# A change to a kernel

A Trainium2 kernel in raw Bass. Each change is traced through the code before it is run; then its result is given, and at the end why.

## The inputs

From the reference program:

~~~python
D_MODEL = 1024
BATCH = 1
SEQ = 512
DEPTH = 1
CHUNK = 64
Q_BLOCK = 128
MIX_WIDTH = D_MODEL
CONV_CH = MIX_WIDTH // 2
CONV_K = 31
N_HEADS = 8
V_HEAD_DIM = (MIX_WIDTH - CONV_CH) // N_HEADS
QK_NOPE_DIM = 64
QK_ROPE_DIM = 32
QK_HEAD_DIM = QK_NOPE_DIM + QK_ROPE_DIM
Q_LORA_RANK = D_MODEL // 4
KV_LORA_RANK = D_MODEL // 8
ROPE_THETA = 10000.0
IN_WIDTH = 2 * CONV_CH + Q_LORA_RANK + KV_LORA_RANK + QK_ROPE_DIM
N_GROUPS = 4
EXPERTS_PER_GROUP = 8
N_EXPERTS = N_GROUPS * EXPERTS_PER_GROUP
TOP_K = 2
D_EXPERT = D_MODEL // 4
EPS = 1e-6
DEPTH_2 = 2
HEAD_DIM = 64
SWA_Q_HEADS = 8
SWA_KV_HEADS = 2
SWA_G = SWA_Q_HEADS // SWA_KV_HEADS
DSA_Q_HEADS = 8
DSA_KV_HEADS = 1
DSA_G = DSA_Q_HEADS // DSA_KV_HEADS
IDX_HEADS = 8
IDX_DIM = 32
TOPK_MAX = 256
WINDOW = 128
BLOCK = 128
PLE_DIM = 256
MIX_WIDTH_2 = (SWA_Q_HEADS + DSA_Q_HEADS) * HEAD_DIM
D_FF = -(-(8 * D_MODEL) // (3 * 256)) * 256
DN_ALPHA = (2 * DEPTH_2) ** 0.25
DN_BETA = (8 * DEPTH_2) ** -0.25
NEG = -1e30
def setup_inputs(seed=0):
    out = dict(first_inputs(seed))
    for name, value in second_inputs(seed + 1).items():
        if name != "x":
            out[name + "_2"] = value
    return out
def setup_inputs(seed=0):
    import zlib
    import numpy as np
    out = dict(_drawn_inputs(seed))
    spreads = {}
    factors = {'b_ada': 4.89,
     'norm_mix': 8.0,
     'conv_b': 8.0,
     'conv_ln_g': 8.0,
     'conv_ln_b': 8.0,
     'q_a_norm': 8.0,
     'kv_a_norm': 8.0,
     'q_norm': 8.0,
     'k_norm': 8.0,
     'norm_ffn': 7.461,
     'b_group': 64.0,
     'b_expert': 8.0,
     'attn_sinks_2': 8.0,
     'idx_k_g_2': 64.0,
     'idx_k_b_2': 64.0}
    for name, (base, spread) in spreads.items():
        noise = np.random.default_rng([zlib.crc32(name.encode()), seed]).standard_normal(out[name].shape)
        drawn = base * np.exp(spread * noise) if base else spread * noise
        out[name] = __import__('jax').numpy.asarray(drawn.astype(out[name].dtype))
    for name, factor in factors.items():
        out[name] = (out[name] * factor).astype(out[name].dtype)
    return out
~~~

## The kernel

This version passes the check below. Parts that the changes do not touch are left out, as marked.

~~~python
from contextlib import ExitStack
import numpy as np
import concourse.bass as bass
from concourse import mybir
P = 128
F32, F32R, BF16, I32 = mybir.dt.float32, mybir.dt.float32r, mybir.dt.bfloat16, mybir.dt.int32
ALU = mybir.AluOpType
ACT = mybir.ActivationFunctionType
AX = mybir.AxisListType.X
S, D = 512, 1024
T, C8 = S // P, D // P
CONV, TAPS = 512, 31
MC = CONV // P
PAD = TAPS - 1
NH, NOPE, ROPE, VD = 8, 64, 32, 64
# ... lines 16 to 21 left out
NE = NG * EPG
FE = D // 4
EPS, LN_EPS = 1e-6, 1e-5
NEG = -1e30
HD = 64
# ... lines 27 to 34 left out
GU, DN = C8 * 2 * FE, 2 * D
# ... lines 36 to 45 left out
GU_SLOT = [2, 3, 0, 1, 4, 5, 6] + [[2, 3, 0, 1, 4][n % 5] for n in range(NE - 7)]
DN_SLOT = [0, 1, 2, 3, 4] + [n % 4 for n in range(NE - 5)]
# ... lines 48 to 85 left out
    def __init__(self, before=None):
        self.before = before or [0] * 8
# ... lines 88 to 98 left out
        self.eng, self.sem, self.n = eng, sem, 0
# ... lines 100 to 132 left out
        for half in range(2):
# ... lines 134 to 158 left out
        for half in range(t == 0, 2):
            b.take(("mix", t, half))
    for kind, t in ROUTE_ORDER:
        for half in range(2 if kind == "h2T" else 1):
# ... lines 163 to 166 left out
def plan_layer(before):
    b = Banks(before)
    for t in range(T):
        for half in range(2):
# ... lines 171 to 212 left out
    for t in range(T):
        for half in range(2):
            b.take(("mix", t, half))
    for t in range(T - 2):
        for half in range(2):
# ... lines 218 to 221 left out
        for half in range(2):
# ... lines 223 to 227 left out
        for half in range(2):
            b.take(("pg", t, half))
    for t in range(T):
        for half in range(2):
            b.take(("dn", t, half), bank=2 * t + half)
    return b
def split_product(pe, ps, x, w, start, stop):
    xh, xl = x
    wh, wl = w
    pe.matmul(ps, xh, wh, start=start, stop=False)
    pe.matmul(ps, xh, wl, start=False, stop=False)
    return pe.matmul(ps, xl, wh, start=False, stop=stop)
def build(nc, i, out, stop=None):
    ctx = ExitStack()
    with ctx:
        arena = ctx.enter_context(nc.sbuf_tensor("arena", [P, ARENA], F32))
        origin = nc.sbuf_base - 4 * ARENA
        def part(name, off, *shape, dt=F32R):
            ap = nc.alloc_sbuf_tensor_at(name, [P, int(np.prod(shape))], dt, offset=origin + 4 * off)[:]
            if len(shape) == 2:
                return ap.rearrange("p (a b) -> p a b", a=shape[0])
            if len(shape) == 3:
                return ap.rearrange("p (a b c) -> p a b c", a=shape[0], b=shape[1])
            return ap
        def at(off, *shape, dt=F32):
            n = int(np.prod(shape))
            ap = arena[:, off:off + n]
            if dt == BF16:
                ap = arena[:, off:off + n // 2].bitcast(BF16)
            elif dt == I32:
                ap = ap.bitcast(I32)
            if len(shape) == 2:
                return ap.rearrange("p (a b) -> p a b", a=shape[0])
            if len(shape) == 3:
                return ap.rearrange("p (a b c) -> p a b c", a=shape[0], b=shape[1])
            if len(shape) == 4:
                return ap.rearrange("p (a b c d) -> p a b c d", a=shape[0], b=shape[1], c=shape[2])
            return ap
        cursor = [0]
        def new(*shape, dt=F32):
            o = cursor[0]
            n = int(np.prod(shape))
            cursor[0] += (n + 1) // 2 if dt == BF16 else n
            cursor[0] += cursor[0] % 2
            return at(o, *shape, dt=dt)
        def sem(name):
            return ctx.enter_context(nc.semaphore(name))
# ... lines 275 to 291 left out
        first_small = cursor[0]
        c_in = new(C8)
        c_silu = new(C8)
        columns = cursor[0]
# ... lines 296 to 298 left out
        conv_b = new(MC)
        cln_g = new(MC)
        cln_b = new(MC)
# ... lines 302 to 305 left out
        conv_w = new(MC, TAPS)
        rows = cursor[0]
# ... lines 308 to 322 left out
        end_small, cursor[0] = cursor[0], first_small
# ... lines 324 to 337 left out
        assert cursor[0] <= end_small
        cursor[0] = end_small
        gate_a = new(D)
        gate_f = new(D)
        cursor[0] += -cursor[0] % 8
        X = new(T, D)
        H = new(T, D)
        HT = new(C8, S)
        base = cursor[0]
        rt0 = base
        ada_ring = at(base, C8, 1024)
        ada_h = at(cursor[0] - C8 * S - T * D, C8, 1024)
        ada_ht = at(cursor[0] - C8 * S, C8, 512)
# ... lines 351 to 357 stand in the diff
        KT = at(off + NH * S, NH, S)
        V = at(off + 2 * NH * S, T, NH * VD)
        mod_row1 = at(off + NH * S + 2048, 2048)
        gate_part1 = at(off + 2 * NH * S + T * NH * VD, 2, 512)
        off += C8 * IN1
        w_q = at(off, 2, NH * QK)
        off += 2 * NH * QK
        w_kv = at(off, NH * (NOPE + VD))
        off += NH * (NOPE + VD)
        off += C8 * (NG + NE)
# ... lines 368 to 373 stand in the diff
        tap_rows = at(off, CONV)
        latT = at(off + T * LAT, 3, S)
        Pr = at(off, 3, S)
        PT = at(off + 3 * S, 3, S)
# ... lines 378 to 390 left out
        square_junk = [K.rearrange("p t h d -> p (t h d)")[:, t * D:(t + 1) * D] for t in range(3)] + [at(off, D)]
        off += 2048
        assert off <= ARENA, off
        H0 = cursor[0] - C8 * S - T * D
# ... lines 395 to 401 stand in the diff
        off = base + 5 * GU + 5 * DN
        rows_at = [off, off + D, H0 + T * D + 2 * D, H0 + T * D + 3 * D, off + 2 * D]
        G = [at(o, D) for o in rows_at]
        XT = [at(o, C8, P) for o in rows_at]
# ... lines 406 to 458 left out
        offB = base
# ... lines 460 to 475 left out
        pg_hi = part("w_pg_hi", offB, C8, D)
# ... lines 477 to 481 left out
        gu_lo = [part("gate_up_lo0", offB + C8 * rest, 2, C8, P), part("gate_up_lo1", H0, 2, C8, P)]
        HT_hi = part("ht_hi", H0 + T * D, C8, S)
        a_hi = [part(f"product_hi{n}", H0 + 2 * D + n * S, S) for n in range(2)]
        a_lo = [part(f"product_lo{n}", H0 + 3 * D + n * S, S) for n in range(2)]
        o = offB + C8 * IN2
        w_o2 = part("w_o_whole", o, C8, D, dt=F32)
        w_o2_lo = part("w_o_lo", o, C8, D)
        w_o2_hi = {**{m: part(f"w_o_hi{m}", offB + 9 * D + (m - 4) * D, D) for m in OUT_FIRST},
                   **{m: part(f"w_o_hi{m}", H0 + (m + 2) % 4 * D, D) for m in OUT_LAST}}
        assert 9 * D >= o_turned + 7 * S and 13 * D <= C8 * IN2
        gu_hi = [part(f"gate_up_hi{n}", o + 4 * D + n * 2 * D, 2, C8, P) for n in range(2)]
        dn_hi1, dn_lo1 = part("down_hi1", o + 4 * D, D), part("down_lo1", o + 5 * D, D)
# ... lines 494 to 497 left out
        gu = [part(f"gate_up_whole{n}", o + n * 2 * D, 2, C8, P, dt=F32) for n in range(2)]
        o += C8 * D
        PJ = at(o, T, IN2)
        HT_lo = part("ht_lo", o, C8, S)
        SF = at(o + C8 * S, 2, S)
        o += T * IN2
        w_pg = part("w_pg_whole", o, C8, D, dt=F32)
        pg_lo = part("w_pg_lo", o, C8, D)
        w_dn = part("down_whole", o, DN_SLOTS, D, dt=F32)
        dn_hi = [part("down_hi0", o + DN_SLOTS * D, D), dn_hi1]
        dn_lo = [part("down_lo0", o + (DN_SLOTS + 1) * D, D), dn_lo1]
# ... lines 509 to 516 left out
        O2 = part("heads", H0, 2, 4, S, dt=F32)
# ... lines 518 to 535 left out
            def read(self, eng, key, i=0):
                n, u = self.b.where[key]
                eng.wait_ge(bank_full[n], self.b.before[n] + u + 1 + i * self.b.uses[n])
                return bank[n]
            def free(self, ins, key):
                ins.then_inc(bank_free[self.b.where[key][0]], 1)
# ... lines 542 to 548 left out
        u1 = Use(b1)
# ... lines 550 to 562 left out
        s_win = sem("w_in_w_out_loaded")
        s_wq = sem("w_q_w_kv_w_route_loaded")
        s_const = sem("constants")
        s_apart = sem("apart")
# ... lines 567 to 570 left out
        s_xhat = sem("x_normalised_x1_normalised")
        s_mod = sem("mod_done")
        s_conv = sem("conv_taps_done")
        s_cent = sem("conv_centred")
# ... lines 575 to 580 stand in the diff
        s_latn = sem("latents_normalised")
        s_hss = sem("head_sums")
        s_hstd = sem("head_std")
        s_rot = sem("heads_rotated")
# ... lines 585 to 669 left out
        def apart(eng):
            eng.sem_inc(s_apart, 1)
# ... lines 672 to 698 left out
        def _(sp):
# ... lines 700 to 707 left out
            sp.dma_start(w_in, i["w_in"][0].rearrange("(p c) n -> p c n", c=C8)).then_inc(s_win, 16)
# ... lines 709 to 721 left out
            sp.dma_start(w_out[:, 0:4], i["w_out"][0, 0:512].rearrange("(m p) n -> p m n", p=P)).then_inc(s_win, 16)
            sp.dma_start(w_out[:, 4:8], i["w_out"][0, 512:1024].rearrange("(m p) n -> p m n", p=P)).then_inc(s_win, 16)
            def load_last_gate_up(s):
                for done, cs in ((s_first, slice(0, C8 // 2)), (s_gu[s], slice(C8 // 2, C8))):
                    for k, w in enumerate(("w_gate_e", "w_up_e")):
                        sp.dma_start(ring[s][:, k, cs], i[w][0][NE - 1].rearrange("(p c) n -> p c n", c=C8)[:, cs]).then_inc(done, 16)
            def load_gate_up(e, s):
                for k, w in enumerate(("w_gate_e", "w_up_e")):
                    sp.dma_start(ring[s][:, k], i[w][0][bass.ds(e, 1)].rearrange("a (p c) n -> (a p) c n", c=C8)).then_inc(s_gu[s], 16)
            def load_down(e, s):
                sp.dma_start(ring_d[s], i["w_down_e"][0][bass.ds(e, 1)].rearrange("a (p c) n -> (a p) c n", c=2)).then_inc(s_dn[s], 16)
# ... lines 733 to 742 stand in the diff
            def save_tokens(t):
                sp.wait_ge(s_xhat, T + t + 1)
                sp.dma_start(token_rows[t * P:(t + 1) * P], H[:, t]).then_inc(s_saved, 16)
            save_x(0)
            save_x(1)
            save_tokens(0)
# ... lines 749 to 759 stand in the diff
            sp.wait_ge(s_saved, 16 * T)
            u1.read(sp, ("logit", T - 1, 0))
            load_gate_up(5, GU_SLOT[5])
            sp.wait_ge(s_xsaved, 16 * T)
            load_gate_up(6, GU_SLOT[6])
            for p in range(EPAIRS - 2):
                sp.wait_ge(m_gu, p + 1)
                for e in range(NE):
                    if loads(GU_SLOT, e)[2] == p:
                        if e == NE - 1:
                            load_last_gate_up(GU_SLOT[e])
                        else:
                            load_gate_up(e, GU_SLOT[e])
                sp.wait_ge(m_y, p + 1)
                for e in range(NE):
                    if loads(DN_SLOT, e)[2] == p:
                        load_down(e, DN_SLOT[e])
                if p == EXTRA_AT - 3:
                    sp.wait_ge(s_extra, 1)
                    extras = sp.value_load(n_extra[0:1, 0:1], min_val=1, max_val=EXTRAS)
                    with sp.Fori(0, extras) as x:
                        e = sp.value_load(extra_i[0:1, bass.ds(x, 1)], min_val=0, max_val=NE - 1)
                        sp.wait_ge(m_extra, step(x - 1, 9))
                        load_gate_up(e, GU_EXTRA)
                        load_down(e, DN_EXTRA)
# ... lines 785 to 798 left out
            for l in range(LAYERS):
                def of(name):
                    return i[name][l:l + 1]
                if l:
                    sp.wait_ge(b_free, l + 1)
                    apart(sp)
# ... lines 805 to 809 left out
                apart(sp)
# ... lines 811 to 813 left out
                apart(sp)
                sp.dma_start(w_o2, of("w_o_2").rearrange("a (m p) n -> (a p) m n", p=P)).then_inc(d_o2, 16)
                u2.read(sp, TURNED[-1], l)
                apart(sp)
# ... lines 818 to 820 left out
                apart(sp)
                sp.dma_start(p_in, of("p_2").rearrange("l b (t p) n -> (l b p) t n", p=P)).then_inc(d_pp, 16)
                sp.dma_start(w_pg, of("w_pg_2").rearrange("a (p c) n -> (a p) c n", c=C8)).then_inc(d_pg, 16)
                u2.read(sp, ("mix", 0, 0), l)
                apart(sp)
                sp.dma_start(w_pp, of("w_pp_2").rearrange("a (c p) n -> (a p) c n", p=P)).then_inc(d_pp, 16)
                u2.read(sp, ("mix", T - 1, 1), l)
                apart(sp)
# ... lines 829 to 835 left out
                apart(sp)
# ... lines 837 to 839 left out
                apart(sp)
                for f in range(FC):
                    if f >= DN_SLOTS:
                        y_dlo.wait(sp, l, f - DN_SLOTS + 1)
                        apart(sp)
# ... lines 845 to 853 left out
        def _(pool):
# ... lines 855 to 867 left out
            own.mark(pool.affine_select(ident, ident, [[-1, P]], ALU.not_equal, 1.0, base=0, channel_multiplier=1))
            own.mark(pool.affine_select(before_me, before_me, [[1, P]], ALU.is_gt, 0.0, base=0, channel_multiplier=-1))
            own.mark(pool.memset(chunk_mask[0:CHUNK, CHUNK:P], NEG))
            own.mark(pool.affine_select(own_mask, own_mask, [[-1, P]], ALU.is_ge, NEG, base=0, channel_multiplier=1))
            own.mark(pool.affine_select(prev_mask, prev_mask, [[1, P]], ALU.is_gt, NEG, base=0, channel_multiplier=-1))
# ... lines 873 to 877 left out
            pool.wait_ge(s_win, 16)
# ... lines 879 to 892 left out
            own.mark(pool.iota(ramp, [[-1, NE]], base=NE, channel_multiplier=0, allow_small_or_imprecise_dtypes=True))
            own.mark(pool.iota(slot0, [[HALF, NE]], base=0, channel_multiplier=0, allow_small_or_imprecise_dtypes=True))
            own.mark(pool.iota(row_ids, [[1, 2], [2 * P, T]], base=-ABSENT, channel_multiplier=2, allow_small_or_imprecise_dtypes=True))
            own.mark(pool.iota(token, [[0, 2], [P, T]], base=-ABSENT, channel_multiplier=1, allow_small_or_imprecise_dtypes=True))
            own.mark(pool.iota(column, [[1, P]], base=0, channel_multiplier=0, allow_small_or_imprecise_dtypes=True))
            own.mark(pool.iota(column_h, [[1, P]], base=0, channel_multiplier=0, allow_small_or_imprecise_dtypes=True))
            own.mark(pool.iota(slot_h, [[HALF, NE]], base=0, channel_multiplier=0, allow_small_or_imprecise_dtypes=True))
# ... lines 900 to 923 left out
            apart(pool)
            for p in range(EPAIRS):
                if p + ROWS < EPAIRS:
                    gather(p + ROWS)
                if p == EXTRA_AT - 2:
                    pool.wait_ge(s_extra, 2)
                    apart(pool)
# ... lines 931 to 933 left out
                if p == EXTRA_AT - 1:
                    extras = pool.value_load(n_extra[0:1, 0:1], min_val=1, max_val=EXTRAS)
                    with pool.Fori(0, extras) as x:
# ... lines 937 to 941 left out
                        apart(pool)
# ... lines 943 to 949 left out
            def rstd_of(t, ready, done):
                ready()
                apart(pool)
                own.link(pool.tensor_scalar(lrs[:, t:t + 1], bag[:, t, 1:2], LN_EPS, None, ALU.add))
                done(pool.tensor_tensor(lrs[:, t:t + 1], lrs[:, t:t + 1], half_neg[:, 0:1], ALU.pow))
            def input_rstd(t, l):
                pool.wait_ge(s_var, l * T + t + 1)
                apart(pool)
                own.link(pool.tensor_scalar(lrs[:, t:t + 1], bag[:, t, 1:2], 1.0 / D, LN_EPS, ALU.mult, ALU.add))
                pool.tensor_tensor(lrs[:, t:t + 1], lrs[:, t:t + 1], half_neg[:, 0:1], ALU.pow).then_inc(s_lnr, 1)
            with pool.Fori(0, LAYERS) as l:
# ... lines 961 to 964 left out
                apart(pool)
# ... lines 966 to 968 left out
                def rotate(src, dst, heads, t0, t1):
                    nt = t1 - t0
                    r = [rt[:, k, 256:256 + nt * heads * 32].rearrange("p (t h d) -> p t h d", t=nt, h=heads) for k in range(4)]
                    c, s_ = (x[:, t0:t1].unsqueeze(2).broadcast_to([P, nt, heads, 32]) for x in (c32, s32))
# ... lines 973 to 976 left out
                    for d in dst:
                        for k, op, lo in ((0, ALU.subtract, 0), (2, ALU.add, 32)):
# ... lines 979 to 987 left out
                for t in range(T):
                    u2.evacuated(pool, ("in", t, 1), l)
                    apart(pool)
                    rotate(qa, [qa], 8, t, t + 1)
                u2.all_evacuated(pool, [("in", t, 2) for t in range(T)], l)
                apart(pool)
# ... lines 994 to 996 left out
                for t in range(T):
                    u2.evacuated(pool, ("in", t, 3), l)
                    apart(pool)
                    rotate(qb, [qb], 8, t, t + 1)
                u2.all_evacuated(pool, [("in", t, 4) for t in range(T)], l)
                apart(pool)
# ... lines 1003 to 1010 left out
        def _(act):
            own = Chain(act, link_act)
            act.wait_ge(s_c, 16)
            act.activation(c_silu, c_in, ACT.Silu).then_inc(s_silu, 1)
# ... lines 1015 to 1021 left out
            for j in range(4):
                ps = u1.read(act, ("ada", j))
                u1.free(act.copy(mod_row0[:, j * 512:(j + 1) * 512], ps[:]), ("ada", j))
            act.wait_ge(s_mod, 1)
            for c in range(0, C8, 2):
                ps = u1.read(act, ("hT", c))
                u1.free(act.activation(HT[:, c], ps[:], ACT.Identity, bias=mod[:, 0, c:c + 1],
                                       scale=mod[:, 1, c:c + 1]), ("hT", c))
            for m in range(MC):
# ... lines 1031 to 1034 left out
            for j in (4, 5):
                ps = u1.read(act, ("ada", j))
                u1.free(act.copy(gate_part0[:, j - 4], ps[:]), ("ada", j))
            for t in range(T):
                ps = u1.read(act, ("lat", t))
                u1.free(act.copy(LATB[:, t], ps[:, 0:LAT]), ("lat", t))
# ... lines 1041 to 1046 left out
            def mod_part(j):
                ps = u1.read(act, ("ada", j))
                u1.free(act.copy(mod_row1[:, (j - 6) * 512:(j - 5) * 512], ps[:]), ("ada", j))
            mod_part(8)
            mod_part(9)
            for t in range(T):
                for half in range(2):
                    hs = slice(4 * half, 4 * half + 4)
                    ps = u1.read(act, ("q", t, half))
                    u1.free(act.copy(Q[:, t, hs], ps[:, 0:384].rearrange("p (h d) -> p h d", d=QK)), ("q", t, half))
                    ps = u1.read(act, ("kv", t, half))
                    kv = ps[:].rearrange("p (h d) -> p h d", d=NOPE + VD)
                    own.mark(act.copy(K[:, t, hs, 0:NOPE], kv[:, :, 0:NOPE]))
                    u1.free(act.copy(V[:, t, 256 * half:256 * half + 256].rearrange("p (h d) -> p h d", d=VD),
# ... lines 1061 to 1063 left out
            for j in (10, 11):
                ps = u1.read(act, ("ada", j))
                u1.free(act.copy(gate_part1[:, j - 10], ps[:]), ("ada", j))
            act.wait_ge(s_hss, 1)
            act.activation(hr, hss, ACT.Sqrt).then_inc(s_hstd, 1)
            for h in range(NH):
                ps = u1.read(act, ("qT", h))
                u1.free(act.copy(QT[0:QK, h], ps[0:QK, :]), ("qT", h))
            for h in range(1, NH, 2):
                ps = u1.read(act, ("kT", h))
                u1.free(act.copy(KT[0:QK, h], ps[0:QK, :]), ("kT", h))
            def take_pt(n):
# ... lines 1076 to 1079 left out
                u1.free(act.copy(PT[:, n % 3, 0:(t + 1) * P], ps[:, 0:(t + 1) * P]), ("pT", t, h))
            n = 0
            for t in range(T):
                for h in range(NH):
                    w = (t + 1) * P
                    if n >= 3:
                        take_pt(n - 3)
                    act.wait_ge(s_negmax, n + 1)
                    ps = u1.read(act, ("s", t, h))
                    ins = act.activation(Pr[:, n % 3, 0:w], ps[:, 0:w], ACT.Exp, bias=nmx[:, t, h:h + 1],
# ... lines 1090 to 1100 stand in the diff
                    act.wait_ge(s_csum, m - 1)
                act.activation(stat[:, m % 2], DW[:, m], ACT.Square).then_inc(s_csq, 1)
            ps = u1.read(act, ("var",))
# ... lines 1104 to 1110 stand in the diff
            for t in range(T):
                ps = u1.read(act, ("h2T", t, 0))
                for c in range(C8 // 2):
                    ins = act.activation(HT[:, c, t * P:(t + 1) * P], ps[:, c * P:(c + 1) * P], ACT.Identity,
                                         bias=mod[:, 2, c:c + 1], scale=mod[:, 3, c:c + 1])
# ... lines 1116 to 1120 left out
            def silu(b):
                return act.activation(SG[:, b], bank[b][:, 0:FE], ACT.Silu)
            def copy_at(b):
                return act.copy(AT[:, b], bank[2 + b][:, 0:2 * P].rearrange("p (c m) -> p c m", c=2))
            def modulate(b):
                for c in range(C8 // 2):
                    ins = act.activation(XT[b][:, c], bank[6 + c // 4][:, c % 4 * P:(c % 4 + 1) * P], ACT.Identity,
                                         bias=mod[:, 2, c:c + 1], scale=mod[:, 3, c:c + 1])
# ... lines 1129 to 1165 left out
            def squares(t, l):
# ... lines 1167 to 1169 left out
                act.activation(square_out[:, t % 2], X[:, t], ACT.Square, bias=bag[:, t, 0:1], accum_out=bag[:, t, 1:2]).then_inc(s_var, 1)
            for l in range(LAYERS):
                own.restart()
                def take_in(t, j):
                    a, b = IN_CUTS[j]
                    ps = u2.read(act, ("in", t, j), l)
                    u2.free(act.copy(PJ[:, t, a:b], ps[:, 0:b - a]), ("in", t, j))
                def take_turned(key, dst):
                    ps = u2.read(act, key, l)
                    u2.free(act.copy(dst, ps[:]), key)
                def take_tile(kind, t):
                    for half in range(2):
                        ps = u2.read(act, (kind, t, half), l)
                        u2.free(act.copy(HT[:, 4 * half:4 * half + 4, t * P:(t + 1) * P], ps[:].rearrange("p (c m) -> p c m", c=4)),
                                (kind, t, half))
                def split_x1(t):
                    for half in range(2):
                        ps = u2.read(act, ("x1T", t, half), l)
                        y_xhi.inc(act.copy(HT_hi[:, 4 * half:4 * half + 4, t * P:(t + 1) * P], ps[:].rearrange("p (c m) -> p c m", c=4)))
                def gate_up_high(it, s):
# ... lines 1190 to 1192 left out
                    act.copy(gu_hi[s], gu[s]).then_inc(f_hi, 1)
                def ff_silu(it, s):
# ... lines 1195 to 1197 left out
                    act.activation(SF[:, s], bank[2 * s][:], ACT.Silu).then_inc(f_s, 1)
                def down_high(f):
# ... lines 1200 to 1202 left out
                    act.copy(dn_hi[f % 2], w_dn[:, f % DN_SLOTS])
                    act.wait_ge(f_a, l * FC + f + 1 + CREDIT)
                    y_dhi.inc(act.copy(a_hi[f % 2], aT[:, f]))
# ... lines 1206 to 1240 left out
                def take_pt(p):
                    w = width(2 * p) * (3 - parts(p))
                    for k in range(parts(p)):
# ... lines 1244 to 1246 left out
                        u2.free(act.copy(PT2[:, SLOT[p, k], 0:w], ps[:, 0:w]), ("pT", p, k))
                def out_high(m):
                    act.wait_ge(d_o2, 16 * (l + 1))
                    y_ghi.inc(act.copy(w_o2_hi[m], w_o2[:, m]))
                def take_sums(g):
# ... lines 1252 to 1254 left out
                    u2.free(act.copy(SUMS2[:, g % 2], ps[:]), ("sums", g))
                def heads_high(g):
                    kind, t, _ = UNITS[8 * g]
                    u2.evacuated(act, ("o", kind, t), l)
                    ms, ts = slice(0, 4) if kind == "a" else slice(4, 8), slice(t * P, (t + 1) * P)
                    y_ghi.inc(act.copy(HT_hi[:, ms, ts], O2[:, 0 if kind == "a" else 1, :, ts]))
                for i in range(PAIRS):
# ... lines 1262 to 1275 left out
                    for n in (2 * i, 2 * i + 1):
                        h = UNITS[n][2]
                        ps = u2.read(act, ("s", kind, t, h), l)
                        u2.free(act.activation(Pr2[:, n % 4, 0:w], ps[:, 0:w], ACT.Exp, bias=nmx2[:, kk, t, h:h + 1],
                                               scale=HD ** -0.5, accum_out=ls2[:, kk, t, h:h + 1]), ("s", kind, t, h))
# ... lines 1281 to 1299 left out
                apart(act)
                for c in range(C8):
                    y_ghi.inc(act.copy(pg_hi[:, c], w_pg[:, c]))
# ... lines 1303 to 1321 left out
                apart(act)
# ... lines 1323 to 1338 left out
        def _(dve):
# ... lines 1340 to 1348 left out
            def angles(cos, sin, blk, f0, n):
# ... lines 1350 to 1354 left out
                for part in TWO_PI:
                    own.link(dve.scalar_tensor_tensor(sin, cos, -part, sin, ALU.mult, ALU.add))
# ... lines 1357 to 1366 left out
            u1.free(dve.tensor_copy(conv_w, ps[:, 0:MC * 32].rearrange("p (m k) -> p m k", m=MC)[:, :, 0:TAPS]), ("taps",))
# ... lines 1368 to 1384 left out
            for c in range(1, C8, 2):
                ps = u1.read(dve, ("hT", c))
                u1.free(dve.tensor_scalar(HT[:, c], ps[:], mod[:, 1, c:c + 1], mod[:, 0, c:c + 1],
                                          ALU.mult, ALU.add), ("hT", c))
            def conv(m, k):
                if k == 0:
                    u1.evacuated(dve, ("val", m))
                    own.mark(dve.tensor_scalar(DW[:, m], U[:, m, 0:S], conv_w[:, m, 0:1], conv_b[:, m:m + 1], ALU.mult, ALU.add))
                    return
                own.settle()
                ins = dve.scalar_tensor_tensor(DW[:, m], U[:, m, k:k + S], conv_w[:, m, k:k + 1], DW[:, m], ALU.mult, ALU.add)
# ... lines 1396 to 1399 left out
            for m in range(MC):
# ... lines 1401 to 1415 left out
            for k in range(EARLY_TAPS[MC], HEAD_TAPS):
# ... lines 1417 to 1432 left out
            for n, B in enumerate((Q, K)):
# ... lines 1434 to 1450 left out
                own.mark(dve.tensor_tensor(x1, r[0], r[1], ALU.subtract))
# ... lines 1452 to 1475 left out
            for n in range(T * NH + 3):
                if n < T * NH:
                    row_max(n)
                for _ in range((0, 1, 2, 2)[min(n // NH, T - 1)]):
                    if k < MC * TAPS:
                        conv(k // TAPS, k % TAPS)
                        k += 1
# ... lines 1483 to 1497 stand in the diff
                for half in range(2):
                    cs = slice(512 * half, 512 * half + 512)
                    ps = u1.read(dve, ("mix", t, half))
                    u1.free(dve.tensor_tensor(xtmp[:, half], ps[:], gate_a[:, cs], ALU.mult), ("mix", t, half))
                for half in range(2):
                    cs = slice(512 * half, 512 * half + 512)
                    u1.evacuated(dve, ("mix", t, half))
                    ins = dve.tensor_tensor(X[:, t, cs], X[:, t, cs], xtmp[:, half], ALU.add)
# ... lines 1506 to 1513 left out
            def modulated(t):
                ps = u1.read(dve, ("h2T", t, 1))
                for c in range(C8 // 2, C8):
                    ins = dve.tensor_scalar(HT[:, c, t * P:(t + 1) * P], ps[:, (c - 4) * P:(c - 3) * P], mod[:, 3, c:c + 1], mod[:, 2, c:c + 1],
# ... lines 1518 to 1535 left out
            u1.evacuated(dve, ("mix", T - 1, 1))
# ... lines 1537 to 1547 left out
            dve.tensor_tensor(gexp, GL, wide(ered[:, :, 0], NG), ALU.subtract).then_inc(s_gdiff, 1)
# ... lines 1549 to 1558 left out
            dve.tensor_tensor(ered[:, :, 4], ered[:, :, 2], ered[:, :, 1], ALU.subtract).then_inc(s_ediff, 1)
# ... lines 1560 to 1609 left out
            def gate_rows(b, n=4):
                for half in range(2):
                    cs = slice(512 * half, 512 * half + 512)
                    ins = dve.tensor_tensor(Y[:, b, cs], bank[n + half][:], gate_f[:, cs], ALU.mult)
                return ins
            def count_extras():
# ... lines 1616 to 1626 left out
                own.mark(dve.tensor_tensor(extra_e, pre[k], cnt, ALU.subtract))
# ... lines 1628 to 1630 left out
            def name_extras():
# ... lines 1632 to 1635 left out
                own.link(dve.tensor_tensor(here, here, begun, ALU.subtract))
# ... lines 1637 to 1710 left out
            def scale(t, l, scratch, shift):
# ... lines 1712 to 1731 left out
            with dve.Fori(0, LAYERS) as l:
# ... lines 1733 to 1845 left out
                def heads_low(j):
                    y_ghi.wait(dve, l, HIGH["heads", 6 if j in OUT_FIRST else 7])
# ... lines 1848 to 1879 left out
                def split_x1(t):
                    for half in range(2):
# ... lines 1882 to 1884 left out
                        u2.free(dve.tensor_tensor(HT_lo[place], ps[:].rearrange("p (c m) -> p c m", c=4), HT_hi[place].bitcast(F32), ALU.subtract),
                                ("x1T", t, half))
                def gate_up_low(it, s):
                    dve.wait_ge(f_hi, l * FC + it * 2 + s + 1 + CREDIT)
                    dve.tensor_tensor(gu_lo[s], gu[s], gu_hi[s].bitcast(F32), ALU.subtract).then_inc(f_lo, 1)
# ... lines 1890 to 1894 left out
                def down_low(f):
                    y_dhi.wait(dve, l, f + 1)
                    dve.tensor_tensor(dn_lo[f % 2], w_dn[:, f % DN_SLOTS], dn_hi[f % 2].bitcast(F32), ALU.subtract)
                    y_dlo.inc(dve.tensor_tensor(a_lo[f % 2], aT[:, f], a_hi[f % 2].bitcast(F32), ALU.subtract))
                dve.wait_ge(d_ln1, 32 * (l + 1))
                for t in range(T):
                    for half in range(2):
                        cs = slice(512 * half, 512 * half + 512)
                        ps = u2.read(dve, ("mix", t, half), l)
                        u2.free(dve.scalar_tensor_tensor(X[:, t, cs], X[:, t, cs], ALPHA, ps[:], ALU.mult, ALU.add), ("mix", t, half))
                    u2.all_evacuated(dve, [("mix", t, half) for half in range(2)], l)
# ... lines 1906 to 1913 left out
                for t in range(T):
                    for half in range(2):
                        u2.evacuated(dve, ("pg", t, half), l)
                        cs = slice(512 * half, 512 * half + 512)
                        y_ple.inc(dve.tensor_tensor(PLB[:, t, cs], PLB[:, t, cs], SF[:, n % 2], ALU.mult))
# ... lines 1919 to 1939 left out
                for t in range(T):
                    for half in range(2):
                        cs = slice(512 * half, 512 * half + 512)
                        ps = u2.read(dve, ("dn", t, half), l)
                        u2.free(dve.scalar_tensor_tensor(X[:, t, cs], X[:, t, cs], 1.0, ps[:], ALU.mult, ALU.add,
# ... lines 1945 to 1947 left out
                    if t:
                        scale(t - 1, l + 1, centred[(t - 1) % 2], lnB)
                    centre(t, l + 1, centred[t % 2], lnG)
                scale(T - 1, l + 1, centred[(T - 1) % 2], lnB)
        @block.tensor
        def _(pe):
            def ada(j):
# ... lines 1955 to 1957 left out
                cols = slice(512 * (j % 2), 512 * (j % 2) + 512) if w.shape[-1] > 512 else slice(0, 512)
# ... lines 1959 to 1984 left out
            for m in range(MC):
# ... lines 1986 to 1993 left out
            pe.wait_ge(s_win, 16)
            for m in range(MC):
                for kind, c0 in (("val", 0), ("gate", CONV)):
                    ps = u1.begin(pe, (kind, m))
                    for c in range(C8):
                        ins = pe.matmul(ps[:], w_in[:, c, c0 + m * P:c0 + (m + 1) * P], HT[:, c], start=c == 0, stop=c == C8 - 1)
# ... lines 2000 to 2002 left out
            for t in range(T):
                ps = u1.begin(pe, ("lat", t))
                for c in range(C8):
                    ins = pe.matmul(ps[:, 0:LAT], HT[:, c, t * P:(t + 1) * P], w_in[:, c, 2 * CONV:], start=c == 0, stop=c == C8 - 1)
# ... lines 2007 to 2015 left out
            for t in range(T):
                ts = slice(t * P, (t + 1) * P)
                for half in range(2):
                    ps = u1.begin(pe, ("q", t, half))
                    for c in range(2):
                        ins = pe.matmul(ps[:, 0:384], latT[:, c, ts], w_q[:, c, 384 * half:384 * half + 384], start=c == 0, stop=c == 1)
                    u1.full(ins, ("q", t, half))
                    ps = u1.begin(pe, ("kv", t, half))
                    u1.full(pe.matmul(ps[:], latT[:, 2, ts], w_kv[:, 512 * half:512 * half + 512], start=True, stop=True), ("kv", t, half))
# ... lines 2025 to 2065 left out
            for j in range(4):
                for t in range(T):
                    u1.evacuated(pe, ("o", t))
                turn(("oT", j), [O[:, t, j * P:(j + 1) * P] for t in range(T)])
            ps = u1.begin(pe, ("mean",))
            pe.wait_ge(s_conv, MC)
# ... lines 2072 to 2087 stand in the diff
            mix(0, 0, heads)
            ps = u1.begin(pe, ("var",))
            for m in range(MC):
                pe.wait_ge(s_csq, m + 1)
                ins = pe.matmul(ps[:], ones, stat[:, m % 2], start=m == 0, stop=m == MC - 1)
# ... lines 2093 to 2107 stand in the diff
                    pe.wait_ge(s_xhat, T + t + 1)
                    for half in range(2):
                        turn((kind, t, half), [H[:, t, c::C8] for c in range(4 * half, 4 * half + 4)])
                else:
# ... lines 2112 to 2114 left out
                    for c in range(C8):
                        ins = pe.matmul(ps[:, 0:NG + NE], HT[:, c, t * P:(t + 1) * P], w_route[:, c], start=c == 0, stop=c == C8 - 1)
# ... lines 2117 to 2134 left out
            def half_rows(h):
                return slice(HALF * h, HALF * h + HALF)
# ... lines 2137 to 2144 left out
            def gate_up(p):
# ... lines 2146 to 2149 left out
                for e in (2 * p, 2 * p + 1):
                    s, n, _ = loads(GU_SLOT, e)
# ... lines 2152 to 2155 left out
                for c in range(C8):
                    if p == EPAIRS - 1 and c == C8 // 2:
                        pe.wait_ge(s_gu[s], 32 * n)
                    for h in range(2):
                        ins = pe.matmul(bank[b][half_rows(h)], XT[p % ROWS][:, c, half_rows(h)], ring[GU_SLOT[2 * p + h]][:, :, c], start=c == 0, stop=c == C8 - 1)
# ... lines 2161 to 2173 left out
            def down(p):
# ... lines 2175 to 2180 left out
                for e in (2 * p, 2 * p + 1):
                    s, n, _ = loads(DN_SLOT, e)
                    pe.wait_ge(s_dn[s], 16 * n)
                for half in range(2):
                    for c in range(2):
                        for h in range(2):
                            ins = pe.matmul(bank[down_bank(p) + half][half_rows(h)], AT[:, b, c, half_rows(h)],
                                            ring_d[DN_SLOT[2 * p + h]][:, c, 512 * half:512 * half + 512], start=c == 0, stop=c == 1)
# ... lines 2189 to 2235 left out
            with pe.Fori(0, LAYERS) as l:
# ... lines 2237 to 2244 left out
                def project(t, j):
# ... lines 2246 to 2248 left out
                    for c in range(C8):
                        ins = pe.matmul(ps[:, 0:b - a], HT[:, c, t * P:(t + 1) * P], w_in2[j][:, c], start=c == 0, stop=c == C8 - 1)
# ... lines 2251 to 2372 left out
                def mix(t, half, ms):
                    key = ("mix", t, half)
                    ps = u2.begin(pe, key, l) if ms[0] == OUT_FIRST[0] else bank[b2.where[key][0]]
                    ts, cs = slice(t * P, (t + 1) * P), slice(512 * half, 512 * half + 512)
                    for m in ms:
                        ins = split_product(pe, ps[:], (HT_hi[:, m, ts], HT_lo[:, m, ts]), (w_o2_hi[m][:, cs], w_o2_lo[:, m, cs]),
                                            m == OUT_FIRST[0], m == OUT_LAST[-1])
                    if ms is OUT_LAST:
                        u2.full(ins, key)
# ... lines 2382 to 2410 left out
                for t in range(T):
                    for half in range(2):
                        ps = u2.begin(pe, ("pg", t, half), l)
                        for c in range(C8):
                            ts, cs = slice(t * P, (t + 1) * P), slice(512 * half, 512 * half + 512)
# ... lines 2416 to 2432 left out
                for f in range(FC):
                    y_dlo.wait(pe, l, f + 1)
                    for t in range(T):
                        for half in range(2):
                            key = ("dn", t, half)
                            ps = u2.begin(pe, key, l) if f == 0 else bank[b2.where[key][0]]
                            ts, cs = slice(t * P, (t + 1) * P), slice(512 * half, 512 * half + 512)
# ... lines 2440 to 2458 left out
    ins = {k: nc.dram_tensor(k, a.shape, mybir.dt.from_np(a.dtype), kind="ExternalInput").ap() for k, a in arrays.items()}
# ... lines 2460 to 2462 left out
~~~

## The check

Each version is built for the chip and then run in the instruction-level simulator with its race detector on. The run must end, and the outputs must be finite and agree with the reference within bounds. A version can fail by a data race, a semaphore race, a deadlock, NaN or inf, wrong values, a read of memory that it has not written, or a refusal by the build. The simulator fills memory that was never written with NaN and refuses most reads of bytes that still belong to an earlier tile. The race detector takes semaphore waits and drains, with what follows from them, as order. Queue order serves between TensorE's matmuls and transposes, except in the row-tile case below; on another engine it does not order a compute instruction's write after an earlier compute instruction's read, whatever the distance. It also counts as data races, when nothing orders them, two engines on one PSUM bank and 32-partition quadrant, reads included; two matmuls from different row tiles of one tiling mode into one bank and quadrant; and two Pool instructions in which different Q7 cores both read or both write the same 16 partitions, the cores being counted from each operand's start partition. A wait on an engine's compute instruction covers its earlier compute instructions. Most reads of SBUF or PSUM bytes last written under another tensor's name are refused, padding included.

## Change 1, to the kernel above

~~~diff
--- before.py
+++ after.py
@@ -351,7 +351,6 @@
         ada_qk = at(base + 8192 + 2048, C8, 512)
         ADA = {0: (ada_ring, 0, 1), 1: (ada_ring, 0, 1), 2: (ada_h, 1, 1), 3: (ada_h, 1, 1), 4: (ada_ring, 0, 2), 5: (ada_ring, 0, 2),
                8: (ada_ring, 0, 3), 9: (ada_ring, 0, 3), 10: (ada_ring, 0, 4), 11: (ada_ring, 0, 4), 6: (ada_ht, 2, 1), 7: (ada_qk, 3, 1)}
-        w_out = at(base, C8, D)
         off = base + 8192
         w_in = at(off, C8, IN1)
         QT = at(off, NH, S)
@@ -368,6 +367,7 @@
         U = at(off, MC, PAD + S)
         off += MC * (PAD + S)
         DW = at(off, MC, S)
+        conv_whole = part("conv_whole", off, MC, S, dt=F32)
         mod_row0 = at(off, 2048)
         off += MC * S
         LATB = at(off, T, LAT)
@@ -395,7 +395,11 @@
         Q = at(H0, T, NH, QK)
         rope_t = KT.rearrange("p h n -> p (h n)")[:, 0:4 * T * NH * 16].rearrange("p (k n) -> p k n", k=4)
         O = at(H0, T, NH * VD)
-        mixT = HT
+        w_out = part("w_out_whole", base, C8, D, dt=F32)
+        w_out_lo = part("w_out_low", base, C8, D)
+        w_out_hi = part("w_out_high", base + 2 * GU, C8, D)
+        mix_hi = part("mixed_high", cursor[0] - C8 * S, C8, S)
+        mix_lo = part("mixed_low", base + 4 * GU, C8, S)
         ring = [*(at(base + n * GU, 2, C8, FE) for n in range(4)), at(base + 4 * GU + 4 * DN, 2, C8, FE), at(H0 + 2 * D, 2, C8, FE), at(H0 - T * D, 2, C8, FE)]
         ring_d = [*(at(base + 4 * GU + n * DN, 2, D) for n in range(4)), at(base + 5 * GU + 4 * DN, 2, D)]
         Yin = at(base + 4 * GU + 4 * DN, T, 2, D)
@@ -575,6 +579,9 @@
         s_csq = sem("conv_squared")
         s_cnorm = sem("conv_normalised")
         s_yconv = sem("conv_out")
+        s_wohi = sem("w_out_high_parts")
+        s_mhi = sem("mix_high_parts")
+        s_mlow = sem("mix_low_parts")
         s_angle = sem("angles")
         s_latss = sem("latent_sums")
         s_latr = sem("latent_rstd")
@@ -733,10 +740,7 @@
             u1.read(sp, ("oT", 0))
             sp.dma_start(w_route[:, :, 0:NG], i["w_group"][0].rearrange("(p c) n -> p c n", c=C8)).then_inc(s_wq, 16)
             sp.dma_start(w_route[:, :, NG:], i["w_expert"][0].rearrange("(p c) n -> p c n", c=C8)).then_inc(s_wq, 16)
-            for e in range(2):
-                load_gate_up(e, GU_SLOT[e])
-            for e in (0, 1, 4):
-                load_down(e, DN_SLOT[e])
+            load_down(4, DN_SLOT[4])
             def save_x(t):
                 sp.wait_ge(s_x1, t + 1)
                 sp.dma_start(x_rows[t * P:(t + 1) * P], X[:, t]).then_inc(s_xsaved, 16)
@@ -749,11 +753,15 @@
             save_x(2)
             save_tokens(1)
             u1.read(sp, ("mix", T - 1, 1))
-            load_gate_up(2, GU_SLOT[2])
-            load_gate_up(3, GU_SLOT[3])
+            load_gate_up(0, GU_SLOT[0])
+            load_gate_up(1, GU_SLOT[1])
             save_x(3)
             save_tokens(2)
             save_tokens(3)
+            for e in range(2):
+                load_down(e, DN_SLOT[e])
+            for e in range(2, 4):
+                load_gate_up(e, GU_SLOT[e])
             for e in range(2, 4):
                 load_down(e, DN_SLOT[e])
             load_gate_up(4, GU_SLOT[4])
@@ -1090,11 +1098,17 @@
                                          scale=hr[:, 0, t, h:h + 1], accum_out=lsum[:, t, h:h + 1])
                     u1.free(ins, ("s", t, h))
                     n += 1
+            u1.read(act, ("s", T - 1, NH - 1))
+            act.wait_ge(s_win, 16 + 32)
+            apart(act)
             for n in range(T * NH - 3, T * NH):
                 take_pt(n)
+                act.copy(w_out_hi[:, MC + n - T * NH + 3], w_out[:, MC + n - T * NH + 3]).then_inc(s_wohi, 1)
             for j in range(4):
                 ps = u1.read(act, ("oT", j))
-                u1.free(act.copy(mixT[:, 4 + j], ps[:]), ("oT", j))
+                act.copy(mix_hi[:, 4 + j], ps[:]).then_inc(s_mhi, 1)
+            for m in (C8 - 1, *range(MC)):
+                act.copy(w_out_hi[:, m], w_out[:, m]).then_inc(s_wohi, 1)
             for m in range(MC):
                 act.wait_ge(s_cent, m + 1)
                 if m >= 2:
@@ -1104,7 +1118,9 @@
             u1.free(act.activation(stat[:, 0], ps[:], ACT.Sqrt, bias=eps_col[:, 0:1], scale=1.0 / CONV), ("var",))
             for m in range(MC):
                 act.wait_ge(s_cnorm, m + 1)
-                act.activation(mixT[:, m], DW[:, m], ACT.Silu, bias=cln_b[:, m:m + 1], scale=cln_g[:, m:m + 1]).then_inc(s_yconv, 1)
+                act.activation(conv_whole[:, m], DW[:, m], ACT.Silu, bias=cln_b[:, m:m + 1], scale=cln_g[:, m:m + 1]).then_inc(s_yconv, 1)
+                act.wait_ge(s_yconv, m + 1)
+                act.copy(mix_hi[:, m], conv_whole[:, m]).then_inc(s_mhi, 1)
             for t in range(T):
                 act.wait_ge(s_x1, t + 1)
                 act.activation(H[:, t], X[:, t], ACT.Square, accum_out=ss[:, t:t + 1]).then_inc(s_ss, 1)
@@ -1483,15 +1499,31 @@
                 if n >= 4 and (n - 3) % NH == 0:
                     take_o((n - 3) // NH - 1)
             take_o(T - 1)
+            def w_out_low(k):
+                dve.wait_ge(s_wohi, k + 1)
+                m = (MC + k) % C8
+                dve.tensor_tensor(w_out_lo[:, m], w_out[:, m], w_out_hi[:, m].bitcast(F32), ALU.subtract).then_inc(s_mlow, 1)
+            for k in range(3):
+                w_out_low(k)
+            for j in range(4):
+                ps = u1.read(dve, ("oT", j))
+                dve.wait_ge(s_mhi, j + 1)
+                u1.free(dve.tensor_tensor(mix_lo[:, 4 + j], ps[:], mix_hi[:, 4 + j].bitcast(F32), ALU.subtract), ("oT", j))
+            w_out_low(3)
             ps = u1.read(dve, ("mean",))
             for m in range(MC):
                 dve.scalar_tensor_tensor(DW[:, m], ps[:], -1.0 / CONV, DW[:, m], ALU.mult, ALU.add).then_inc(s_cent, 1)
             dve.wait_ge(s_cent, MC)
             u1.free(dve.memset(mx[:, 0, 0:1], 0.0), ("mean",))
+            for k in range(4, C8):
+                w_out_low(k)
             u1.evacuated(dve, ("var",))
             own.link(dve.reciprocal(stat[:, 1], stat[:, 0]))
             for m in range(MC):
                 dve.tensor_tensor(DW[:, m], DW[:, m], stat[:, 1], ALU.mult).then_inc(s_cnorm, 1)
+            for m in range(MC):
+                dve.wait_ge(s_mhi, 4 + m + 1)
+                dve.tensor_tensor(mix_lo[:, m], conv_whole[:, m], mix_hi[:, m].bitcast(F32), ALU.subtract).then_inc(s_mlow, 1)
             def x1(t):
                 if t:
                     dve.wait_ge(s_x1, t)
@@ -2072,16 +2104,15 @@
             for m in range(MC):
                 ins = pe.matmul(ps[:], ones, DW[:, m], start=m == 0, stop=m == MC - 1)
             u1.full(ins, ("mean",))
-            pe.wait_ge(s_win, 16 + 32)
             for j in range(4):
                 u1.evacuated(pe, ("oT", j))
             def mix(t, half, ms):
                 ps = u1.begin(pe, ("mix", t, half)) if ms[0] else bank[u1.b.where[("mix", t, half)][0]]
+                ts, cs = slice(t * P, (t + 1) * P), slice(512 * half, 512 * half + 512)
                 for m in ms:
-                    if m == 0:
-                        pe.wait_ge(s_yconv, MC)
-                    ins = pe.matmul(ps[:], mixT[:, m, t * P:(t + 1) * P], w_out[:, m, 512 * half:512 * half + 512],
-                                    start=m == MC, stop=m == MC - 1)
+                    pe.wait_ge(s_mlow, m - MC + 1 if m >= MC else C8 + MC)
+                    ins = split_product(pe, ps[:], (mix_hi[:, m, ts], mix_lo[:, m, ts]), (w_out_hi[:, m, cs], w_out_lo[:, m, cs]),
+                                        m == MC, m == MC - 1)
                 if m == MC - 1:
                     u1.full(ins, ("mix", t, half))
             heads, convs = range(MC, C8), range(MC)
@@ -2093,15 +2124,13 @@
                 if m < MC - 1:
                     ins.then_inc(s_csum, 1)
             u1.full(ins, ("var",))
-            mix(0, 1, heads)
-            mix(1, 0, heads)
-            for half in range(2):
-                mix(0, half, convs)
-            mix(1, 0, convs)
-            mix(1, 1, [*heads, *convs])
-            for t in range(2, T):
-                for half in range(2):
-                    mix(t, half, [*heads, *convs])
+            places = [(t, half) for t in range(T) for half in range(2)]
+            for t, half in places[1:6]:
+                mix(t, half, heads)
+            for t, half in places[:6]:
+                mix(t, half, convs)
+            for t, half in places[6:]:
+                mix(t, half, [*heads, *convs])
             pe.wait_ge(s_wq, 32 + 32)
             for kind, t in ROUTE_ORDER:
                 if kind == "h2T":
~~~

### Trace

1. Hunks in order.
- Layout: `w_out` leaves the arena. `conv_whole` is laid over `DW`. `w_out_whole` and `w_out_low` share `base`; `w_out_high` is at `base + 2*GU`, `mixed_high` on `HT`, `mixed_low` at `base + 4*GU`.
- Semaphores: `s_wohi`, `s_mhi`, `s_mlow` are added.
- Of the expert loads, only `load_down(4)` stays right after ("oT", 0). Gate/up loads for experts 0 to 3 and down loads 0 and 1 come after ("mix", 3, 1).
- ScalarE: a wait for `s_win` 48, eight `w_out_hi` copies, `mix_hi` copies, and Silu into `conv_whole`.
- VectorE: eight `w_out_low`, and `mix_lo` for heads and convs; it now frees the oT banks.
- TensorE: split products, and six mix groups open before the conv half.

2. Addresses in words past `base`. `GU` = 8*2*256 = 4096, `DN` = 2048, `IN1` = 1440.
- `w_out` and `w_out_lo`: 0..8192. `w_out_hi`: 8192..16384. `mix_lo`: 16384..20480.
- `QT`: 8192..12288. `KT`: 12288..16384. `V`: 16384..18432. `gate_part1`: 18432..19456. `w_in` ends at 19712, and `w_q` follows.
- `mix_hi` starts at `cursor[0] - C8*S`, exactly `HT`, since `base = cursor[0]` follows `HT`.

3. Does `w_out_hi` overwrite live scores operands? Before its first copy ScalarE does `u1.read(act, ("s", T - 1, NH - 1))`. That wait is on the last scores matmul and covers earlier TensorE reads of `QT` and `KT`. `mod_row1` and `ada_qk` lie under `QT`/`KT` and had to be dead before those were filled. The remaining pT and o work uses `PT` and `V`, outside 8192..16384. No overlap with a live read remains.

4. Does `mix_lo` overwrite `V` or `gate_part1` too early? Head rows 4..7 are at 18432..20480, each written after `u1.read(dve, ("oT", j))`. The old SP queue loaded down slots 0 and 1 over these same bytes after waiting only for ("oT", 0), which establishes that every older access is ordered before that transpose. VectorE's wait inherits the order. Rows 0..3 over `V` come later still.

5. Which chunk does each `s_wohi` count mean? ScalarE copies m = 4, 5, 6 for n = 29, 30, 31, then `(C8 - 1, *range(MC))` gives 7, 0, 1, 2, 3. VectorE uses `m = (MC + k) % C8`: k=0 gives 4, k=3 gives 7, k=4 gives 0, k=7 gives 3. With `wait_ge(s_wohi, k + 1)` the chunks match.

6. Is the in-place low part legal? VectorE reads `w_out[:, m]` and writes `w_out_lo[:, m]` at identical bytes, element for element. ScalarE's read of that chunk finished by the `s_wohi` wait. No later instruction reads `w_out` chunk m under `w_out_whole`. TensorE reads `w_out_low`, the last name written, and `w_out_high`, written by ScalarE. Every new TensorE operand is written as F32R by a compute engine. Each subtract has at most one PSUM input.

7. The oT banks. ScalarE reads the bank and increments `s_mhi`; VectorE waits `s_mhi >= j + 1` before reading the same bank, so no two engines are on it together. The old free by ScalarE is gone, and VectorE frees once. TensorE's `u1.evacuated(pe, ("oT", j))` therefore covers both `mix_hi` and `mix_lo` for heads.

8. `s_mlow` counts. VectorE gives 3, then 4 after the four head lows, then 8 after k=4..7, then 12 after four conv lows. TensorE waits 1, 2, 3, 4 for m = 4..7 and `C8 + MC` = 12 for convs. Late groups ask for 1..4 after 12 was seen, which passes. All increments come from VectorE in order, so no rival increment can meet a wait.

9. Conv half. `act.activation(conv_whole[:, m], DW[:, m], Silu)` is in place. `act.wait_ge(s_yconv, m + 1)` orders the copy that reads it. VectorE waits `s_mhi` at 5, 6, 7, 8, after four head increments. TensorE's reads of `DW` for the mean precede VectorE's centring, and ScalarE's squares lead through var and `s_cnorm` back to the Silu. No later printed read uses `DW`, so the name change harms nothing.

10. Can this lock? ScalarE takes PT 29..31 with chunk copies between; each needs only `s_win` 48. The `w_out` loads precede SP's oT wait in its queue. What gates those loads is in lines left out. VectorE reaches `w_out_low(0)` after `take_o(3)`, which needs those PT copies but not VectorE's low parts. `w_out_low(3)` needs the fourth copy, after four `mix_hi` copies that need only full oT banks. TensorE's mean needs finished conv taps, and mix(0,0,heads) needs `s_mlow` 4. VectorE reaches 4 before waiting for mean. Then var needs squares, which follow copies 4..8. No cycle appears.

11. Six open mix groups: are their banks distinct? Begin order is (0,0), var, (0,1), (1,0), (1,1), (2,0), (2,1), (3,0), (3,1), from (0,1) on still the order of `plan_first`'s printed mix loop. The body of `take` is left out. With rotation over eight banks, (0,0) to (2,1) plus var use seven banks and (3,0) the eighth; (3,1) returns to (0,0)'s, full by then and freed by x1(0). Each group starts at m == 4 on its first product and stops at m == 3; `ms[0]` is 4 or 0, so begin happens once.

12. SP loads after the change. Slots 2, 3 (8192..16384), down slots 0, 1 (16384..20480) and slots 0, 1 (0..8192) all follow `u1.read(sp, ("mix", T - 1, 1))`, the last mix product. Removing the earlier loads removes the only writes that would hit the new tiles. `load_down(4)` writes 28672..30720, beyond `mix_lo` and with unchanged timing. `HT` is rewritten only after h2T transposes, which TensorE issues after all mixes.

13. Three more semaphores are taken. The Trainium skill's overview gives 256 per core; the total in use is not printed, so no refusal follows.

14. Weighing: the riskiest new access is ScalarE writing `w_out_hi` over `QT`/`KT`, closed by `u1.read(act, ("s", T - 1, NH - 1))`. Next is the shared oT bank, closed by `dve.wait_ge(s_mhi, j + 1)`. Counts, names and reloads agree. The forecast is a pass, with residual doubt over the bank planner, the load gating and the semaphore total.

Verdict before the run: it passes the check (chance of passing: 84 in 100).

### Result

The version passed the check. It also gave the right result on a Trainium2 chip.

## Why change 1 passed

A near version read memory that it had not written, or went out of bounds:

~~~text
RuntimeError: Attempt to read data for sbuf tensor w_out_whole_50 (id: 8) accessed memory that's potentially conflicting with
  - arena (line 243, 
~~~

From that version to this one:

~~~diff
--- before.py
+++ after.py
@@ -352,5 +352,4 @@
         ADA = {0: (ada_ring, 0, 1), 1: (ada_ring, 0, 1), 2: (ada_h, 1, 1), 3: (ada_h, 1, 1), 4: (ada_ring, 0, 2), 5: (ada_ring, 0, 2),
                8: (ada_ring, 0, 3), 9: (ada_ring, 0, 3), 10: (ada_ring, 0, 4), 11: (ada_ring, 0, 4), 6: (ada_ht, 2, 1), 7: (ada_qk, 3, 1)}
-        w_out = at(base, C8, D)
         off = base + 8192
         w_in = at(off, C8, IN1)
@@ -397,5 +396,5 @@
         rope_t = KT.rearrange("p h n -> p (h n)")[:, 0:4 * T * NH * 16].rearrange("p (k n) -> p k n", k=4)
         O = at(H0, T, NH * VD)
-        w_out_whole = part("w_out_whole", base, C8, D, dt=F32)
+        w_out = part("w_out_whole", base, C8, D, dt=F32)
         w_out_lo = part("w_out_low", base, C8, D)
         w_out_hi = part("w_out_high", base + 2 * GU, C8, D)
@@ -1120,7 +1119,7 @@
             for m in range(MC):
                 act.wait_ge(s_cnorm, m + 1)
-                act.activation(DW[:, m], DW[:, m], ACT.Silu, bias=cln_b[:, m:m + 1], scale=cln_g[:, m:m + 1]).then_inc(s_yconv, 1)
+                act.activation(conv_whole[:, m], DW[:, m], ACT.Silu, bias=cln_b[:, m:m + 1], scale=cln_g[:, m:m + 1]).then_inc(s_yconv, 1)
                 act.wait_ge(s_yconv, m + 1)
-                act.copy(mix_hi[:, m], DW[:, m]).then_inc(s_mhi, 1)
+                act.copy(mix_hi[:, m], conv_whole[:, m]).then_inc(s_mhi, 1)
             for t in range(T):
                 act.wait_ge(s_x1, t + 1)
@@ -1504,5 +1503,5 @@
                 dve.wait_ge(s_wohi, k + 1)
                 m = (MC + k) % C8
-                dve.tensor_tensor(w_out_lo[:, m], w_out_whole[:, m], w_out_hi[:, m].bitcast(F32), ALU.subtract).then_inc(s_mlow, 1)
+                dve.tensor_tensor(w_out_lo[:, m], w_out[:, m], w_out_hi[:, m].bitcast(F32), ALU.subtract).then_inc(s_mlow, 1)
             for k in range(3):
                 w_out_low(k)
~~~

The easiest place to break is the name under which bytes were last written. The check's rule, borne out by the message, refuses most reads of bytes last written under another tensor's name, even at the same address.

In this version `w_out = part("w_out_whole", base, C8, D, dt=F32)` replaces the arena view. The unchanged loads `sp.dma_start(w_out[:, 0:4], ...)` and `sp.dma_start(w_out[:, 4:8], ...)` therefore write `w_out_whole`. ScalarE's high copies and VectorE's `w_out_low` then read that same name, after the `s_win` wait of 48 and after `s_wohi`.

The near version kept `w_out = at(base, C8, D)`, so the loads wrote `arena`, while VectorE subtracted from `w_out_whole[:, m]`. The message names exactly that pair: a read of `w_out_whole_50` conflicting with `arena`.

The near version had a second case of the same kind. Silu wrote `DW`, an arena view, while the unchanged `mix_lo` subtraction read `conv_whole[:, m]`. The run stopped before it, so its refusal is likely but not run. Here Silu writes `conv_whole[:, m]`, and both the copy and the subtraction read it.

The in-place low part is also safe. VectorE's `dve.wait_ge(s_wohi, k + 1)` holds each overwrite of a chunk until ScalarE has copied it.

The trace in hindsight. The forecast was right. Steps 5, 8 and 12 carry the ordering: chunk order 4 to 7 then 0 to 3, `s_mlow` at 3, 4, 8 and 12, and reloads after the last mix product.

The name risk was closed only in part. Step 6 names the writers of TensorE's operands but not who writes `w_out_whole` before ScalarE and VectorE read it. Step 9 quotes the Silu that writes `conv_whole` and looks for later reads of `DW`. Step 14 ranks other accesses as riskiest.

Steps 4, 10, 11 and 13 leaned on left-out lines: earlier accesses under the down slots, load gating, bank rotation and the semaphore total. The pass settles those doubts for this build, and the separate chip run gave the right result.

To carry over. When a change adds a second, typed tensor over bytes that an arena view already covers, trace each first read under the new name back to a write under that same name, unchanged DMA loads included.
